# A change to a kernel

A Trainium2 kernel in raw Bass. Each change is traced through the code before it is run; then its result is given, and at the end why.

## The inputs

From the reference program:

~~~python
D_MODEL = 1024
BATCH = 1
SEQ = 256
DEPTH = 1
N_MIXERS = 2
ATT_HEADS = 8
ATT_HEAD_DIM = D_MODEL // ATT_HEADS
MOBA_BLOCK = 256
MOBA_TOPK = 3
MOBA_QUERY_CHUNK = 32
MLSTM_HEADS = 8
MLSTM_DV = D_MODEL // MLSTM_HEADS
MLSTM_DQK = MLSTM_DV // 2
MLSTM_CHUNK = 64
GATE_SOFTCAP = 15.0
D_FF = 4 * D_MODEL
RMS_EPS = 1e-6
N_ATTN_LAYERS = (DEPTH + N_MIXERS - 1) // N_MIXERS
N_MLSTM_LAYERS = DEPTH // N_MIXERS
DEPTH_2 = 2
N_A_LAYERS = DEPTH_2 // 2
N_B_LAYERS = DEPTH_2 - N_A_LAYERS
HGRN_EXPAND = 128
HGRN_HEADS = D_MODEL // HGRN_EXPAND
HGRN_DK = HGRN_EXPAND
HGRN_DV = D_MODEL // HGRN_HEADS
HGRN_D_KEY = HGRN_HEADS * HGRN_DK
HGRN_D_VAL = HGRN_HEADS * HGRN_DV
HGRN_CHUNK = 64
NSA_HEADS = 16
NSA_KV_HEADS = 4
NSA_GROUP = NSA_HEADS // NSA_KV_HEADS
NSA_HEAD_DIM = D_MODEL // NSA_HEADS
NSA_Q_WIDTH = NSA_HEADS * NSA_HEAD_DIM
N_BRANCH = 3
CMP_BLOCK = 32
CMP_STRIDE = 16
CMP_HIDDEN = 256
SEL_BLOCK = 64
N_SELECT = 16
WINDOW = 512
Q_BLOCK = 128
ROPE_THETA = 10000.0
def setup_inputs(seed=0):
    out = dict(first_inputs(seed))
    for name, value in second_inputs(seed + 1).items():
        if name != "x":
            out[name + "_2"] = value
    return out
def setup_inputs(seed=0):
    import zlib
    import numpy as np
    out = dict(_drawn_inputs(seed))
    spreads = {}
    factors = {'ada_b_2': 3.36,
     'norm_mix_2': 8.0,
     'norm_ffn_2': 8.0,
     'hgrn_out_norm_2': 8.0,
     'kv_ada_b_2': 8.0,
     'kv_norm_2': 28.311,
     'nsa_k_norm_2': 28.271,
     'cmp_pos_2': 34.426,
     'nsa_q_norm_2': 28.24}
    for name, (base, spread) in spreads.items():
        noise = np.random.default_rng([zlib.crc32(name.encode()), seed]).standard_normal(out[name].shape)
        drawn = base * np.exp(spread * noise) if base else spread * noise
        out[name] = __import__('jax').numpy.asarray(drawn.astype(out[name].dtype))
    for name, factor in factors.items():
        out[name] = (out[name] * factor).astype(out[name].dtype)
    return out
~~~

## The kernel

This version passes the check below. Parts that the changes do not touch are left out, as marked.

~~~python
from contextlib import ExitStack
import numpy as np
import concourse.bass as bass
from concourse import mybir
F32 = mybir.dt.float32
F32R = mybir.dt.float32r
BF16 = mybir.dt.bfloat16
ALU = mybir.AluOpType
ACT = mybir.ActivationFunctionType
AX = mybir.AxisListType.X
P = 128
T = 256
TT = T // P
D = 1024
KD = D // P
# ... lines 16 to 29 left out
Q_QKV = 0
Q_WO = Q_QKV + N_QKV
# ... lines 32 to 49 left out
A_QKV = 0
A_WO = A_QKV + N_QKV
# ... lines 52 to 59 left out
VR = {"mix_pre": 0, "ffn_pre": 8, "mix2": 16, "ffn2": 32, "kvn": 48, "c": 56, "pos": 64}
def constants():
    t = np.arange(P)
    ident = np.eye(P, dtype=np.float32)
# ... lines 64 to 105 left out
def build(nc, a, out):
    with ExitStack() as ctx:
        def sb(name, shape, dt=F32):
            return ctx.enter_context(nc.sbuf_tensor(name, shape, dt))
        def sem(name):
            return ctx.enter_context(nc.semaphore(name))
# ... lines 112 to 120 left out
        res = sb("res", [P, TT, D])
        gain_b = sb("gain_b", [P, D])
        small = sb("small", [P, SMALL_W])
        vcol = sb("vcol", [P, 96])
        bcol = sb("bcol", [P, 4 * M_END])
        adacol = sb("adacol", [P, 4 * M_END])
        gs = sb("gs", [P, KD])
# ... lines 128 to 132 left out
        rstd = stat[:, 2:4]
# ... lines 134 to 136 left out
        identb = sb("identb", [P, P], BF16)
        causb = sb("causb", [P, 384], BF16)
        AR = 16592
        arena = sb("arena", [P, AR])
        psum = ctx.enter_context(nc.psum_tensor("psum", [P, 8, 512], F32))
# ... lines 142 to 144 left out
        ident = cst("ident")
# ... lines 146 to 155 left out
        vrow1 = area(11600, P)
        vrow2 = area(11728, P)
# ... lines 158 to 160 left out
        qkv = area(0, TT, 3 * D)
# ... lines 162 to 166 left out
        relu = area(0, TT, 512)
# ... lines 168 to 233 left out
        raw_full = [sem(f"raw_full{s}") for s in range(4)]
        hi_ready = [sem(f"hi_ready{s}") for s in range(4)]
        lo_ready = [sem(f"lo_ready{s}") for s in range(4)]
        used = [sem(f"used{s}") for s in range(4)]
        ada_full = [sem(f"ada_full{s}") for s in range(2)]
# ... lines 239 to 244 stand in the diff
        aff_ready = sem("aff_ready")
        p_sq, p_rstd, p_res = [sem("p_" + s) for s in ("sq", "rstd", "res")]
        evac_a, evac_d = sem("evac_a"), sem("evac_d")
        acc_done = sem("acc_done")
        act_done, gate_done, h_turned, h_sq, h_hi, h_lo = [sem(s) for s in ("act_done", "gate_done", "h_turned", "h_sq", "h_hi", "h_lo")]
        bg_turned, bg_saved = sem("bg_turned"), sem("bg_saved")
        a_qk, a_qks, a_s, a_m, a_e, a_pt, a_pts, a_o, a_os = [sem("a_" + s) for s in ("qk", "qks", "s", "m", "e", "pt", "pts", "o", "os")]
        t_turned, t_hi, t_x = sem("t_turned"), sem("t_hi"), sem("t_x")
        lev_in, onb_in, dist_in, bias_ready = sem("lev_in"), sem("onb_in"), sem("dist_in"), sem("bias_ready")
        g_d, g_f = sem("g_d"), sem("g_f")
        r_qk, r_qks, r_e, r_ee, r_z, r_k, r_s, r_am, r_o, r_os = [
            sem("r_" + s) for s in ("qk", "qks", "e", "ee", "z", "k", "s", "am", "o", "os")]
        r_k7, r_c, r_cs = sem("r_k7"), sem("r_c"), sem("r_cs")
        g_hi, g_lo, ml_ready, am_clear = sem("g_hi"), sem("g_lo"), sem("ml_ready"), sem("am_clear")
        r_ms, r_rs, r_n = sem("r_ms"), sem("r_rs"), sem("r_n")
        nsa_in, knb_in = sem("nsa_in"), sem("knb_in")
        dve, actc, poolc = sem("dve_chain"), sem("act_chain"), sem("pool_chain")
        k_ = {n: sem("k_" + n) for n in ("even", "evens", "wgh", "wgl", "flat", "hid", "hidst", "hidT", "hids", "kc", "kcs", "sq", "rs", "kcd", "kct", "kcts",
                                         "vb", "vbs", "krope", "kT", "kTs", "g", "gts", "gT", "gs", "gm", "qsq", "ksq", "qT", "qTs", "qr0", "qr1", "qrT", "qrTs",
                                         "cs", "cm", "ce", "cp", "cT", "cTs", "co", "cos", "tables", "clear", "free", "mask")}
        w_s, w_m, w_e, w_pt, w_pts, w_o, w_os, w_sum, v_one = [sem("w_" + s) for s in ("s", "m", "e", "pt", "pts", "o", "os", "sum", "one")]
        out_done = sem("out_done")
# ... lines 267 to 271 left out
        UNITS = 2 * NH // 2
# ... lines 273 to 293 left out
        def _(sp):
            def free_slot(s, n):
                if isinstance(n, int) and n == Q_CMP + 1:
                    sp.wait_ge(used[s], n)
                elif not isinstance(n, int) or n > 0:
                    wait(sp, hi_ready[s], n)
                    wait(sp, lo_ready[s], n)
            def wide(w, s, n, nb, width=512):
# ... lines 302 to 304 left out
                sp.dma_start(dst, v[:, :, bass.ds(nb * width, width)]).then_inc(raw_full[s], 32)
            def deep(w, s, n, g, kt=2):
# ... lines 307 to 309 left out
                sp.dma_start(dst, v[:, bass.ds(g * kt, kt), :]).then_inc(raw_full[s], 32)
            def gated(w, s, n, fb):
# ... lines 312 to 314 left out
                sp.dma_start(dst[:, :, 0:256], v[:, :, bass.ds(fb * 256, 256)]).then_inc(raw_full[s], 16)
                sp.dma_start(dst[:, :, 256:512], v[:, :, bass.ds(fb * 256 + FFN, 256)]).then_inc(raw_full[s], 16)
            def pair(w, s, n, c0, c1):
# ... lines 318 to 320 left out
                sp.dma_start(dst[:, :, 0:256], v[:, :, bass.ds(c0, 256)]).then_inc(raw_full[s], 16)
                sp.dma_start(dst[:, :, 256:512], v[:, :, bass.ds(c1, 256)]).then_inc(raw_full[s], 16)
            def ada(w, half, m, nb):
                if not isinstance(m, int) or m > 0:
                    sp.wait_ge(ada_used[half], m)
                v = w.rearrange("(h kt p) n -> h p kt n", h=2, p=P)[half]
                dst = adaw[:, half, :].rearrange("p (k n) -> p k n", k=4)
                sp.dma_start(dst, v[:, :, bass.ds(nb * 512, 512)]).then_inc(ada_full[half], 16)
            def ada_block(m, half):
                w, m0 = (a["kv_ada_w_2"], M_KV) if M_KV <= m < M_L3 else (a["ada_w_2"][m // 6 if m < M_KV else 3], 6 * (m // 6) if m < M_KV else M_L3)
                ada(w, half, m, m - m0)
# ... lines 332 to 347 stand in the diff
            sp.dma_start(dist, a["k_dist"]).then_inc(dist_in, 16)
            for t in range(1, N_QKV + 1):
                for s in range(4):
                    if t < N_QKV:
                        wide(w, s, t + Q_QKV, 2 * t + s // 2)
                    else:
                        deep(a["attn_w_o"][0], s, Q_WO, s)
# ... lines 355 to 414 left out
            sp.wait_ge(r_c, HH)
# ... lines 416 to 452 left out
            for i in range(TT):
                sp.wait_ge(p_res, 11 + i)
                sp.dma_start(out[0].rearrange("(i p) d -> p i d", p=P)[:, i, :], res[:, i, :]).then_inc(out_done, 16)
            sp.wait_ge(out_done, 32)
        @block.gpsimd
        def _(pool):
            gp = nc.gpsimd
            chain = Chain(pool, poolc)
# ... lines 461 to 463 left out
            pool.nop().then_inc(ones_set, 1)
# ... lines 465 to 467 left out
            def norm(j, i):
                pool.wait_ge(n_sq, 2 * j + i + 1)
                rsqrt(ss[:, i:i + 1], rstd[:, i:i + 1], stat[:, 40 + i:41 + i], mhalf[:, 0:1], 1.0 / D, n_rstd)
            def norms(j):
                for i in range(TT):
                    norm(j, i)
            def post(k, i):
                pool.wait_ge(p_sq, 2 * k + i + 1)
                rsqrt(stat[:, 36 + i:37 + i], stat[:, 38 + i:39 + i], stat[:, 42 + i:43 + i], mhalf[:, 0:1], 1.0 / D, p_rstd)
# ... lines 477 to 479 left out
                x = [hs4[:, w, :, 2 * p:2 * p + 2] for w in range(3)]
                rsqrt(x[0], x[1], x[2], mhalf[:, 0:4].rearrange("p (i h) -> p i h", i=TT), 1.0 / DK, r_rs)
            norms(0)
            gp.dma_start(onb[:], a["hgrn_out_norm_2"][0].partition_broadcast(P)).then_inc(onb_in, 16)
# ... lines 484 to 490 stand in the diff
            post(1, 1)
            norms(2)
            pool.wait_ge(p_res, 4)
            gp.dma_start(lev, a["k_levels"]).then_inc(lev_in, 16)
            pool.wait_ge(n_x, 12)
# ... lines 496 to 499 left out
            for n in range(2 * HH):
# ... lines 501 to 507 left out
                gp.tensor_tensor(ke[i][:, 0:NL - 1, :], ee[i][:, 0:NL - 1, :], kT.unsqueeze(1).to_broadcast([P, NL - 1, P]),
                                 ALU.mult).then_inc(r_k, 1)
                if i == 0:
                    gp.tensor_tensor(ke7[h % 2], ee[0][:, NL, :], kT, ALU.mult).then_inc(r_k7, 1)
# ... lines 512 to 533 left out
            pool.wait_ge(n_x, 24)
            gp.dma_start(w2s, a["cmp_w2_2"].rearrange("j (h p) d -> p j h d", p=P)).then_inc(nsa_in, 16)
            gp.tensor_tensor(kcg, knb[:, 0, :], knb[:, 3, :], ALU.mult).then_inc(k_["clear"], 1)
            pool.wait_ge(evac_a, G_KV)
            pool.wait_ge(evac_d, G_KV)
# ... lines 539 to 542 left out
            gp.tensor_tensor(nqr[:, 1], nqr[:, 1], nst[:, 112:128].unsqueeze(2).to_broadcast([P, NH, DN]), ALU.mult).then_inc(k_["qr1"], 1)
            pool.wait_ge(k_["evens"], 1)
            for j in range(2):
                for g in range(2):
                    pos = vcol[:, VR["pos"] + 16 * j + 8 * g:VR["pos"] + 16 * j + 8 * g + 8]
# ... lines 548 to 555 left out
            pool.wait_ge(k_["gs"], 1)
# ... lines 557 to 567 left out
            for u in range(UNITS):
                g, b, hq, bank = unit(u)
# ... lines 570 to 578 left out
        def _(act):
            sc = nc.scalar
            chain = Chain(act, actc)
            unsent = [0] * 4
            def split(s, n, width=2048):
                act.wait_ge(raw_full[s], 32 * n + (32 - 32 * unsent[s]))
                if not isinstance(n, int) or n > 0:
                    act.wait_ge(used[s], n)
                sc.copy(whi[:, s, 0:width], raw[:, s, 0:width]).then_inc(hi_ready[s], 1)
            def norm_square(j, i):
                act.wait_ge(p_res, 2 * (j - 1) + i + 1)
                sc.activation(y[:, i, :], res[:, i, :], ACT.Square, accum_out=ss[:, i:i + 1]).then_inc(n_sq, 1)
            def norm_high(k, i):
                for g in range(2):
                    act.wait_ge(n_affine, 4 * k + 2 * i + g + 1)
                    c = slice(i * P, (i + 1) * P)
                    sc.copy(xhi[:, 4 * g:4 * g + 4, c], xf[:, 4 * g:4 * g + 4, c]).then_inc(n_hi, 1)
            def post(k, i):
                if i == 0:
                    act.wait_ge(acc_done, k + 1)
                else:
                    act.wait_ge(used[3], ACC_END[k] + 1)
                sc.activation(junk[:, i, :], psum[:, 2 * i:2 * i + 2, :].rearrange("p b n -> p (b n)"), ACT.Square,
                              accum_out=stat[:, 36 + i:37 + i]).then_inc(p_sq, 1)
            def turn_high(k, b):
                act.wait_ge(t_turned, 4 * k + b + 1)
                sc.copy(xhi[:, 2 * b:2 * b + 2, :], psum[:, 4 + b, :].rearrange("p (k t) -> p k t", k=2)).then_inc(t_hi, 1)
            def turn(k):
                for b in range(4):
                    turn_high(k, b)
# ... lines 609 to 625 stand in the diff
            sc.copy(distb, dist[:, 0:384])
            sc.copy(causb[:], dist[:, 384:768])
            sc.copy(identb[:], ident)
            for h in range(H1):
                ins = sc.mul(slopeb[:, h, :], ident, 2.0 ** -(8.0 * (h + 1) / H1))
            ins.then_inc(bias_ready, 1)
            act.wait_ge(bias_ready, 1)
# ... lines 633 to 639 stand in the diff
                    act.wait_ge(a_qk, h + 1)
                    if h >= 2:
                        act.wait_ge(a_s, h - 1)
                    sc.mul(qkT[:, h % 2, 0:T], psum[:, h % 2, 0:T], DH1 ** -0.5)
                    sc.copy(qkT[:, h % 2, T:2 * T], psum[:, h % 2, T:2 * T]).then_inc(a_qks, 1)
# ... lines 645 to 649 left out
                    m = st1[:, g % 2, :]
                    sc.activation(pb1[:, g % 2, 0:P], psum[:, 2 + g % 2, 0:P], ACT.Exp, bias=m[:, 0:1], accum_out=m[:, 2:3])
                    sc.activation(pb1[:, g % 2, P:384], psum[:, 2 + g % 2, P:384], ACT.Exp, bias=m[:, 1:2],
                                  accum_out=m[:, 3:4]).then_inc(a_e, 1)
            turn(0)
# ... lines 655 to 670 stand in the diff
                    act.wait_ge(h_turned, 2 * t + b + 1)
                    sc.activation(sq[:, 2 * b:2 * b + 2, :], psum[:, 6 + b, :].rearrange("p (k t) -> p k t", k=2),
                                  ACT.Square).then_inc(h_sq, 1)
                    act.wait_ge(h_sq, 2 * t + b + 1)
                    if last and b == 1:
                        act.wait_ge(used[3], t + Q_FF1)
                    sc.copy(hhi[:, 2 * b:2 * b + 2, :], sq[:, 2 * b:2 * b + 2, :]).then_inc(h_hi, 1)
# ... lines 678 to 691 left out
            def act_of(t):
                sec = HIN_ORDER[t]
                act.wait_ge(evac_d, G_HIN + 2 * t + 2)
                act.wait_ge(evac_a, G_HIN + 2 * t + 2)
                x = hin[:, sec, :, :]
                if sec == 1:
# ... lines 698 to 700 left out
                    sc.activation(hk, x, ACT.Sigmoid, scale=-1.0).then_inc(g_f, 1)
                elif sec != 2:
                    sc.activation(x, x, ACT.Silu).then_inc(g_f, 1)
            def qk_save(h):
# ... lines 705 to 707 left out
                sc.copy(qkTh[h % 2].rearrange("p j t -> p (j t)"), psum[:, 6, :]).then_inc(r_qks, 1)
# ... lines 709 to 717 left out
            for t, sec in enumerate(HIN_ORDER):
                last = t == N_HIN - 1
                for p in range(2):
# ... lines 721 to 727 left out
                    if p == 0 and t == 2:
                        act.wait_ge(g_d, 1)
                        sc.copy(g0hi, hin[:, 1, :, 0:DK]).then_inc(g_hi, 1)
# ... lines 731 to 734 left out
                if t == 0:
                    act.wait_ge(lev_in, 16)
                    act.wait_ge(h_lo, 2 * N_FF1)
                    act.wait_ge(used[3], Q_HIN)
                    sc.copy(MLr, ML[:, 0:NL + 1, :].rearrange("p l t -> p (l t)"))
                    sc.copy(MLx, ML[:, NL + 1, :]).then_inc(ml_ready, 1)
            act.wait_ge(used[3], Q_HOUT)
            def gates_high(b):
                sc.copy(ghi[:, :, b * 256:(b + 1) * 256], hin[:, 1, :, b * 256:(b + 1) * 256]).then_inc(g_hi, 1)
            def cross_save(h):
                act.wait_ge(r_c, h + 1)
                wait(act, r_o, h)
                sc.copy(am[h % 2][:, 2, :], psum[:, 7, 0:P]).then_inc(r_cs, 1)
# ... lines 748 to 831 left out
            sc.copy(maskb, cst("cmask").rearrange("p (i c) -> p i c", i=TT)).then_inc(k_["mask"], 1)
# ... lines 833 to 835 left out
            def turned_save(src, dst, b0=0):
                for b in range(4):
                    act.wait_ge(k_[src], b + 1)
                    sc.copy(dst[:, 2 * b:2 * b + 2, :],
                            psum[:, 4 + b, :].rearrange("p (k t) -> p k t", k=2)).then_inc(k_[src + "s"], 1)
# ... lines 841 to 843 left out
            sc.copy(kt2.rearrange("p j h m -> p j (h m)"), psum[:, 4:6, :]).then_inc(k_["evens"], 1)
            evac(Q_KVA, 1, kkf[:, 0, :])
            act.wait_ge(evac_a, G_KV + 2)
            act.wait_ge(evac_d, G_KV + 2)
# ... lines 848 to 851 left out
            act.wait_ge(used[1], Q_KVB + 1)
            sc.copy(vaug[:, 0, :, :, 0:DN].rearrange("p b h d -> p (b h) d"), psum[:, 0, :].rearrange("p (x d) -> p x d", d=DN)).then_inc(evac_a, 1)
# ... lines 854 to 860 left out
            for s in (2, 3):
                act.nop().then_inc(hi_ready[s], 1)
                unsent[s] = 1
            for s in range(4):
                act.nop().then_inc(hi_ready[s], 1)
            def weights(u):
                g, b, hq, bank = unit(u)
# ... lines 868 to 875 left out
            def weights_save(u):
                g, b, hq, bank = unit(u)
# ... lines 878 to 880 left out
                sc.copy(pT2[u % 2], psum[:, bank:bank + 2, 0:384]).then_inc(w_pts, 1)
            weights(0)
            for w in range(1, UNITS + 1):
# ... lines 884 to 886 left out
                if w == 1:
                    act.wait_ge(k_["hidT"], 1)
                    sc.copy(hid, psum[:, 7, 0:256].rearrange("p (h c) -> p h c", h=2)[:, :, 0:124]).then_inc(k_["hids"], 1)
# ... lines 890 to 896 left out
                elif w == 13:
                    act.wait_ge(k_["cT"], 1)
                    sc.copy(pcT.rearrange("p j t -> p (j t)"), psum[:, 7, :]).then_inc(k_["cTs"], 1)
# ... lines 900 to 909 left out
        def _(v):
            ve = nc.vector
            chain = Chain(v, dve)
            def split(s, n, width=2048):
                v.wait_ge(hi_ready[s], n + 1)
                ve.tensor_tensor(wlo[:, s, 0:width], raw[:, s, 0:width], whi[:, s, 0:width].bitcast(F32),
                                 ALU.subtract).then_inc(lo_ready[s], 1)
# ... lines 917 to 932 left out
            def ada_save(m, bank=7):
                v.wait_ge(ada_turned, m + 1)
                ve.tensor_copy(adacol[:, bass.ds(m * 4, 4)], psum[:, bank, 0:4]).then_inc(ada_saved, 1)
            def mods(key, gain, upto, n=24):
                c = LCOL[key]
                v.wait_ge(ada_saved, upto)
                v.wait_ge(vec_saved, 2)
                ve.tensor_tensor(adacol[:, c:c + n], adacol[:, c:c + n], bcol[:, c:c + n], ALU.add).then_inc(aff_ready, 1)
                v.wait_ge(aff_ready, ("order", 0, 1, "kv", 2, 3).index(key))
                affine_cols(c, gain)
            def affine_cols(c, gain):
                chain(ve.tensor_copy(sh[:], adacol[:, c:c + 8]))
# ... lines 945 to 950 stand in the diff
                affine(k, j, i, 1, shift)
                low(k, i, 0)
                low(k, i, 1)
            def affine(k, j, i, g, shift=True):
                v.wait_ge(n_turned, 4 * j + 2 * i + g + 1)
                for q in range(4):
                    kt = 4 * g + q
                    src = psum[:, 4 + 2 * i + g, q * P:(q + 1) * P]
                    dst = xf[:, kt, i * P:(i + 1) * P]
                    if shift:
                        ins = ve.tensor_scalar(dst, src, gs[:, kt:kt + 1], sh[:, kt:kt + 1], ALU.mult, ALU.add)
                    else:
                        ins = ve.tensor_scalar(dst, src, gs[:, kt:kt + 1], None, ALU.mult)
                ins.then_inc(n_affine, 1)
            def low(k, i, g):
                v.wait_ge(n_hi, 4 * k + 2 * i + g + 1)
                c = slice(i * P, (i + 1) * P)
                ve.tensor_tensor(xlo[:, 4 * g:4 * g + 4, c], xf[:, 4 * g:4 * g + 4, c],
                                 xhi[:, 4 * g:4 * g + 4, c].bitcast(F32), ALU.subtract).then_inc(n_x, 1)
# ... lines 970 to 976 left out
            def evac(n, p, dst):
                v.wait_ge(used[2 * p + 1], n + 1)
                ve.tensor_copy(dst, psum[:, 2 * p + 1, 0:dst.shape[-1]]).then_inc(evac_d, 1)
            def gained(k, i):
# ... lines 981 to 986 left out
                else:
                    v.wait_ge(used[3], ACC_END[k] + 1)
# ... lines 989 to 991 left out
                chain(ve.tensor_tensor(y[:, i, :], acc, gain_b[:], ALU.mult))
            def residual(k, i):
                gained(k, i)
                if k < 2:
                    v.wait_ge(p_rstd, 2 * k + i + 1)
                    ve.scalar_tensor_tensor(res[:, i, :], y[:, i, :], stat[:, 38 + i:39 + i], res[:, i, :],
                                            ALU.mult, ALU.add).then_inc(p_res, 1)
                else:
                    ve.tensor_tensor(res[:, i, :], res[:, i, :], y[:, i, :], ALU.add).then_inc(p_res, 1)
# ... lines 1001 to 1013 stand in the diff
                for p in range(2):
# ... lines 1015 to 1021 stand in the diff
                ada_save(t)
            qkv_step(0)
            with v.Fori(1, N_QKV) as t:
                qkv_step(t)
            for h in range(H1 + 3):
# ... lines 1027 to 1044 left out
                if 3 <= h:
# ... lines 1046 to 1049 left out
                    for i in range(TT):
                        ins = ve.tensor_scalar(ob1[:, i, g * DH1:(g + 1) * DH1], psum[:, 6 + g % 2, i * P:(i + 1) * P],
                                               m[:, 4 + i:5 + i], None, ALU.mult)
                    ins.then_inc(a_os, 1)
            turn(0)
            ada(A_WO, 0)
            ada(A_WO, 1)
            chain(ve.tensor_copy(gs[:], vcol[:, 8:16]))
            split(0, Q_FF1)
# ... lines 1059 to 1068 stand in the diff
                if prior is not None:
                    ada_save(prior)
                if m is not None:
                    ada(m, 0)
                    ada(m, 1)
                split(1, t + (Q_FF1 + 1))
                if m is not None:
                    ada_save(m)
                if more is not None:
# ... lines 1078 to 1102 left out
            def q_part(n):
# ... lines 1104 to 1110 left out
                ve.tensor_tensor(qe[i][h % 2][:, 0:w, :], ee[i][:, 0:w, :], psum[:, 6, i * P:(i + 1) * P].unsqueeze(1)
                                 .to_broadcast([P, w, P]), ALU.mult).then_inc(r_z, 1)
# ... lines 1113 to 1148 left out
            def pick(h):
# ... lines 1150 to 1153 left out
                for l, m in enumerate(LEVELS[1:]):
                    src = s2[:, :, 64 + 64 * l:128 + 64 * l].rearrange("p i (j r) -> p i j r", r=m)
# ... lines 1156 to 1291 left out
            ve.tensor_tensor(nkd.rearrange("p i b h r d -> p (i b h) r d"), kr.rearrange("p x h d -> p (x h) d").unsqueeze(2).to_broadcast([P, 16, 2, DN]),
                             nst[:, 32:48].unsqueeze(2).unsqueeze(3).to_broadcast([P, 16, 2, DN]), ALU.mult).then_inc(k_["krope"], 1)
            v.wait_ge(used[1], Q_KVB + 1)
            ve.tensor_copy(vaug[:, 1, :, :, 0:DN].rearrange("p b h d -> p (b h) d"), psum[:, 1, :].rearrange("p (x d) -> p x d", d=DN)).then_inc(evac_d, 1)
            v.wait_ge(k_["hid"], 1)
            for s in (2, 3):
                v.nop().then_inc(lo_ready[s], 1)
            for s in range(4):
                v.nop().then_inc(lo_ready[s], 1)
            gate_save(2, 0)
            def maxima(u):
                g, b, hq, bank = unit(u)
# ... lines 1304 to 1308 left out
                ve.tensor_reduce(m[:, :, 1], psum[:, bank:bank + 2, P:384], AX, ALU.max, negate=True).then_inc(w_m, 1)
            def scaled(u):
                g, b, hq, bank = unit(u)
# ... lines 1312 to 1321 left out
                ve.tensor_tensor(dst, o[:, :, :, 0:DN], r.unsqueeze(3).to_broadcast([P, TT, 2, DN]), ALU.mult).then_inc(w_os, 1)
            ng = nst[:, 128:160]
            def compressed(w):
# ... lines 1325 to 1352 left out
                elif w == 11:
# ... lines 1354 to 1358 left out
                    ve.tensor_tensor(pc, pc, ng.unsqueeze(2).to_broadcast([P, TT * NH, 16]), ALU.mult).then_inc(k_["cp"], 1)
# ... lines 1360 to 1363 left out
                elif w in (UNITS - 1, UNITS):
                    i = w - (UNITS - 1)
                    bank = unit(UNITS - 3 + i)[3]
# ... lines 1367 to 1370 left out
                    ve.tensor_tensor(o, o, psum[:, bank:bank + 2, :].rearrange("p x (j n) -> p x j n", j=2), ALU.add).then_inc(k_["cos"], 1)
# ... lines 1372 to 1391 left out
        def _(pe):
            te = nc.tensor
            def mm(dst, lhsT, rhs, start=True, stop=True, open_=False):
                return te.matmul(dst, lhsT, rhs, start=start, stop=stop, skip_group_check=open_)
            def three(dst, lhi, llo, s, c0, n, start, stop, open_=False):
                wh, wl = whi[:, s, c0:c0 + n], wlo[:, s, c0:c0 + n]
                mm(dst, lhi, wh, start, False, open_)
# ... lines 1399 to 1410 stand in the diff
                        kt = 2 * b + q
                        ins = te.transpose(psum[:, 4 + b, q * T + i * P:q * T + (i + 1) * P], x[:, i, kt * P:(kt + 1) * P], ident)
                ins.then_inc(t_turned, 1)
            def turn(k, x):
                for b in range(4):
                    turn_part(b, x)
            def item_ready(s, n):
                pe.wait_ge(lo_ready[s], n + 1)
            def project(n, g, width=512, fresh=None, between=None):
                for p in range(2):
                    if not isinstance(g, int) or g >= 2:
                        pe.wait_ge(evac_a, g + p - 1)
                        pe.wait_ge(evac_d, g + p - 1)
                    for half in range(2):
                        s = 2 * p + half
                        item_ready(s, n)
                        for i in range(TT):
                            if fresh is not None and p == 0:
                                pe.wait_ge(n_x, 4 * fresh + 2 * i + half + 1)
                            project_part(n, p, half, i, width)
                    if p == 0 and between is not None:
                        between()
            def project_part(n, p, half, i, width=512):
                s = 2 * p + half
                for k in range(4):
                    kt = 4 * half + k
                    ins = three(psum[:, 2 * p + i, 0:width], xhi[:, kt, i * P:(i + 1) * P], xlo[:, kt, i * P:(i + 1) * P],
                                s, k * width, width, kt == 0, kt == KD - 1)
                if i == TT - 1:
# ... lines 1440 to 1446 stand in the diff
                        pe.wait_ge(n_x, 4 * fresh + 2 * i + half + 1)
                        project_part(n, 0, half, i, width)
                        if i == 0 and half == 0:
                            norm(j, 1)
                for half in range(2):
# ... lines 1452 to 1462 stand in the diff
                                        s, k * D + f * 512, 512, kt == 0, kt == KD - 1)
                    if i == 1:
                        ins.then_inc(used[s], 1)
                    elif s == 3:
                        ins.then_inc(acc_done, 1)
                part(0, 0)
                part(0, 1)
                if late is not None:
                    late(2)
                part(1, 0)
                if late is not None:
                    late(3)
                part(1, 1)
                if gated is not None:
                    gate(gated, 0)
                if m is not None:
                    pe.wait_ge(t_x, 4 * turned + 4)
                    ada(m)
                for i in range(TT):
                    part(2, i)
                    part(3, i)
            def ada(m, bank=7):
                pe.wait_ge(ada_used[1], m + 1)
                for c in range(4):
                    for z in (0, 64):
                        ins = mm(psum[z:z + 64, bank, c:c + 1], adaacc[:, c * P + z:c * P + z + 64], ones[:])
                ins.then_inc(ada_turned, 1)
            def gate(key, k, bank=4):
                pe.wait_ge(aff_ready, ("order", 0, 1, "kv", 2, 3).index(key))
                wait(pe, bg_saved, k)
                for kt in range(KD):
                    c = LCOL[key] + 16 + kt
                    ins = mm(psum[:, bank + kt // 4, (kt % 4) * P:(kt % 4 + 1) * P], adacol[:, c:c + 1].to_broadcast([P, P]), ident)
                ins.then_inc(bg_turned, 1)
            def open_acc():
# ... lines 1498 to 1511 stand in the diff
                pe.wait_ge(ada_saved, t + A_QKV)
                ada(t + A_QKV)
            pe.wait_ge(bias_ready, 1)
            pe.wait_ge(evac_a, G_HIN)
            pe.wait_ge(evac_d, G_HIN)
            for h in range(H1 + 3):
# ... lines 1518 to 1525 left out
                if 1 <= h <= H1:
# ... lines 1527 to 1533 left out
                    mm(psum[:, 2 + g % 2, P:384], x[:, P:T], x[:, T:2 * T], False, True, True).then_inc(a_s, 1)
# ... lines 1535 to 1542 left out
                if 3 <= h:
# ... lines 1544 to 1546 left out
                        pe.wait_ge(a_os, g - 1)
                    o = psum[:, 6 + g % 2, :]
                    vv = qkv[:, :, 2 * D + g * DH1:2 * D + (g + 1) * DH1]
                    mm(o[:, 0:P], pT1[:, g % 2, 0:P], vv[:, 0, :])
                    mm(o[:, P:T], pT1[:, g % 2, P:T], vv[:, 0, :], True, False)
# ... lines 1552 to 1558 stand in the diff
                    ins = three(psum[:, bank + i, :], xhi[:, kt, i * P:(i + 1) * P], xlo[:, kt, i * P:(i + 1) * P],
                                s, k * 512, 512, kt == 0, kt == KD - 1)
# ... lines 1561 to 1567 stand in the diff
                for i in range(TT):
                    for s in range(2):
                        item_ready(s, n)
                        pe.wait_ge(n_x, 4 * fresh + 2 * i + s + 1)
                        up_part(n, s, i, 0)
                        if i == 0 and s == 0:
                            norm(j, 1)
            def up(n, slots=(0, 1)):
                for s in slots:
                    item_ready(s, n)
                    for i in range(TT):
                        up_part(n, s, i, 4)
            def down(n, kts, last=False, slots=(2, 3), h0=0):
                for s in slots:
                    item_ready(s, n)
                    for i in range(TT):
                        for f in range(2):
                            for k in range(kts):
                                kt = kts * (s - 2) + k
# ... lines 1587 to 1591 left out
                    ins.then_inc(used[s], 1)
            def hidden1(t, saved):
                pe.wait_ge(act_done, 2 * t + 2)
                for b in range(2):
                    if b == 1:
                        pe.wait_ge(ada_saved, saved)
                    for q in range(2):
                        for i in range(TT):
                            kt = 2 * b + q
# ... lines 1601 to 1666 left out
            pe.wait_ge(evac_a, G_Q - 1)
            pe.wait_ge(evac_d, G_Q - 1)
            exponents(1)
            pe.wait_ge(evac_a, G_Q)
            pe.wait_ge(evac_d, G_Q)
# ... lines 1672 to 1788 left out
            def turned(src, dst):
# ... lines 1790 to 1831 left out
            pe.wait_ge(evac_a, G_KV + 2)
            pe.wait_ge(evac_d, G_KV + 2)
# ... lines 1834 to 1836 left out
            for k in range(16):
                for j in range(2):
# ... lines 1839 to 1841 left out
                    if k % 8 == 7:
                        ins.then_inc(used[s], 1)
            pe.wait_ge(used[1], Q_CMP + 1)
            for s in (2, 3):
                pe.nop().then_inc(used[s], 1)
            pe.nop().then_inc(k_["hid"], 1)
            pe.wait_ge(evac_a, G_END)
            pe.wait_ge(evac_d, G_END)
            gate(2, 2, 0)
            def heads_scores(u):
                g, b, hq, bank = unit(u)
# ... lines 1853 to 1868 left out
            def weights_turn(u):
                g, b, hq, bank = unit(u)
# ... lines 1871 to 1875 left out
            def values(u):
                g, b, hq, bank = unit(u)
# ... lines 1878 to 1886 left out
            def compressed(w):
# ... lines 1888 to 1904 left out
                elif w == 6:
                    pe.wait_ge(k_["vbs"], 1)
                    pe.wait_ge(k_["kcd"], 1)
                    te.transpose(psum[:, 7, 128:188], kcd[0:60, :, :].rearrange("p j d -> p (j d)"), ident[0:60, 0:60]).then_inc(k_["kct"], 1)
# ... lines 1909 to 1926 left out
                elif w in (UNITS - 1, UNITS):
                    i = w - (UNITS - 1)
                    bank = unit(UNITS - 3 + i)[3]
                    pe.wait_ge(k_["cTs"], 1)
                    pe.wait_ge(w_pts, UNITS - 2 + i)
                    for j in range(2):
                        for x in range(2):
                            r = slice(64 * x, 64 * x + 64)
                            ins = mm(psum[:, bank + x, j * T:(j + 1) * T], pcT[r, 2 * i + j, :],
# ... lines 1936 to 1939 left out
            for w in range(UNITS + 2):
                if 1 <= w <= UNITS:
                    weights_turn(w - 1)
                if w + 1 < UNITS:
                    heads_scores(w + 1)
# ... lines 1945 to 1950 stand in the diff
            mlp2(Q_F2B, HT_F2B, 2 * N_FF2, 5, 6, 3, 3)
_INS = ["x", "norm_mix_pre", "norm_mix_post", "norm_ffn_pre", "norm_ffn_post", "w_up", "w_down", "attn_w_qkv", "attn_w_o",
        "c_2", "ada_w_2", "ada_b_2", "norm_mix_2", "norm_ffn_2", "hgrn_w_in_2", "hgrn_out_norm_2", "hgrn_w_out_2",
        "kv_ada_w_2", "kv_ada_b_2", "kv_norm_2", "nsa_w_kv_2", "nsa_k_norm_2", "cmp_pos_2", "cmp_w1_2", "cmp_w2_2",
# ... lines 1955 to 1968 left out
~~~

## The check

Each version is built for the chip and then run in the instruction-level simulator with its race detector on. The run must end, and the outputs must be finite and agree with the reference within bounds. A version can fail by a data race, a semaphore race, a deadlock, NaN or inf, wrong values, a read of memory that it has not written, or a refusal by the build. The simulator fills memory that was never written with NaN and refuses most reads of bytes that still belong to an earlier tile.

## Change 1, to the kernel above

~~~diff
--- before.py
+++ after.py
@@ -239,6 +239,7 @@
         ada_used = [sem(f"ada_used{s}") for s in range(2)]
         ada_step, ada_turned, ada_saved = sem("ada_step"), sem("ada_turned"), sem("ada_saved")
         consts_in, x_in, vec_in = sem("consts_in"), [sem(f"x_in{i}") for i in range(TT)], sem("vec_in")
+        mix_in, mix_turned, gs_ready = sem("mix_in"), sem("mix_turned"), sem("gs_ready")
         vec_turned, vec_saved, c_ready, ones_set = sem("vec_turned"), sem("vec_saved"), sem("c_ready"), sem("ones_set")
         gain_in = sem("gain_in")
         n_sq, n_rstd, n_y, n_turned, n_affine, n_hi, n_x = [sem("n_" + s) for s in ("sq", "rstd", "y", "turned", "affine", "hi", "x")]
@@ -332,16 +333,8 @@
             sp.dma_start(small[:], a["k_small"]).then_inc(consts_in, 16)
             for i in range(TT):
                 sp.dma_start(res[:, i, :], a["x"][0].rearrange("(i p) d -> p i d", p=P)[:, i, :]).then_inc(x_in[i], 16)
-            for name, src in (("mix_pre", a["norm_mix_pre"]), ("ffn_pre", a["norm_ffn_pre"]), ("mix2", a["norm_mix_2"]),
-                              ("ffn2", a["norm_ffn_2"]), ("c", a["c_2"])):
-                r = src.rearrange("l (k p) -> (l k) p", p=P)
-                sp.dma_start(vrow1[VR[name]:VR[name] + r.shape[0], :], r).then_inc(vec_in, 16)
-            sp.dma_start(vrow1[VR["kvn"]:VR["kvn"] + 8, :], a["kv_norm_2"].rearrange("(k p) -> k p", p=P)).then_inc(vec_in, 16)
-            sp.dma_start(vrow1[VR["pos"]:VR["pos"] + 32, :],
-                         a["cmp_pos_2"].rearrange("j (a r) d -> (j a) (r d)", r=2)).then_inc(vec_in, 16)
-            sp.dma_start(vrow2[0:72, :], a["ada_b_2"][0:3].rearrange("l (k p) -> (l k) p", p=P)).then_inc(vec_in, 16)
-            sp.dma_start(vrow2[72:88, :], a["kv_ada_b_2"].rearrange("(k p) -> k p", p=P)).then_inc(vec_in, 16)
-            sp.dma_start(vrow2[88:112, :], a["ada_b_2"][3:4].rearrange("l (k p) -> (l k) p", p=P)).then_inc(vec_in, 16)
+            r = a["norm_mix_pre"].rearrange("l (k p) -> (l k) p", p=P)
+            sp.dma_start(vrow1[0:8, :], r).then_inc(mix_in, 16)
             w = a["attn_w_qkv"][0]
             for s in range(4):
                 wide(w, s, 0, s // 2)
@@ -484,7 +477,7 @@
             gp.dma_start(gain_b[:], a["norm_mix_post"][0].partition_broadcast(P)).then_inc(gain_in, 16)
             for i in range(TT):
                 post(0, i)
-                norm(1, i)
+            norms(1)
             pool.wait_ge(p_res, 2)
             gp.dma_start(gain_b[:], a["norm_ffn_post"][0].partition_broadcast(P)).then_inc(gain_in, 16)
             post(1, 0)
@@ -609,17 +602,27 @@
             def evac(n, p, dst):
                 act.wait_ge(used[2 * p + 1], n + 1)
                 sc.copy(dst, psum[:, 2 * p, 0:dst.shape[-1]]).then_inc(evac_a, 1)
+            for name, src in (("ffn_pre", a["norm_ffn_pre"]), ("mix2", a["norm_mix_2"]), ("ffn2", a["norm_ffn_2"]), ("c", a["c_2"])):
+                r = src.rearrange("l (k p) -> (l k) p", p=P)
+                sc.dma_start(vrow1[VR[name]:VR[name] + r.shape[0], :], r).then_inc(vec_in, 16)
+            sc.dma_start(vrow1[VR["kvn"]:VR["kvn"] + 8, :], a["kv_norm_2"].rearrange("(k p) -> k p", p=P)).then_inc(vec_in, 16)
+            sc.dma_start(vrow1[VR["pos"]:VR["pos"] + 32, :],
+                         a["cmp_pos_2"].rearrange("j (a r) d -> (j a) (r d)", r=2)).then_inc(vec_in, 16)
+            sc.dma_start(vrow2[0:72, :], a["ada_b_2"][0:3].rearrange("l (k p) -> (l k) p", p=P)).then_inc(vec_in, 16)
+            sc.dma_start(vrow2[72:88, :], a["kv_ada_b_2"].rearrange("(k p) -> k p", p=P)).then_inc(vec_in, 16)
+            sc.dma_start(vrow2[88:112, :], a["ada_b_2"][3:4].rearrange("l (k p) -> (l k) p", p=P)).then_inc(vec_in, 16)
+            split(0, Q_QKV)
+            norm_high(0, 0)
+            split(1, Q_QKV)
+            norm_high(0, 1)
+            act.wait_ge(vec_turned, 1)
+            sc.copy(vcol[:], psum[:, 2, 0:96]).then_inc(vec_saved, 1)
+            sc.copy(bcol[:], psum[:, 2, 128:128 + 112]).then_inc(vec_saved, 1)
+            for s in (2, 3):
+                split(s, Q_QKV)
             for i in range(TT):
                 act.wait_ge(x_in[i], 16)
                 sc.activation(y[:, i, :], res[:, i, :], ACT.Square, accum_out=ss[:, i:i + 1]).then_inc(n_sq, 1)
-            act.wait_ge(vec_turned, 1)
-            sc.copy(vcol[:], psum[:, 0, 0:96]).then_inc(vec_saved, 1)
-            sc.copy(bcol[:], psum[:, 0, 128:128 + 112]).then_inc(vec_saved, 1)
-            split(0, Q_QKV)
-            norm_high(0, 0)
-            norm_high(0, 1)
-            for s in (1, 2, 3):
-                split(s, Q_QKV)
             act.wait_ge(vec_saved, 1)
             sc.activation(cact[:], vcol[:, VR["c"]:VR["c"] + 8], ACT.Silu).then_inc(c_ready, 1)
             act.wait_ge(dist_in, 16)
@@ -633,7 +636,9 @@
             with act.Fori(0, N_QKV) as t:
                 for p in range(2):
                     split(2 * p, t + 1)
-                    evac(t + Q_QKV, p, qkv[:, 0, bass.ds(t * 1024 + p * 512, 512)])
+                    act.wait_ge(used[2 * p + 1], t + (Q_QKV + 1))
+                    act.wait_ge(n_rstd, 1)
+                    sc.mul(qkv[:, 0, bass.ds(t * 1024 + p * 512, 512)], psum[:, 2 * p, :], rstd[:, 0:1]).then_inc(evac_a, 1)
                     split(2 * p + 1, t + 1)
             for h in range(H1 + 1):
                 if h < H1:
@@ -655,16 +660,17 @@
             split(0, Q_FF1)
             split(1, Q_FF1)
             post(0, 0)
+            norm_high(1, 0)
+            post(0, 1)
             norm_square(1, 0)
-            post(0, 1)
+            norm_high(1, 1)
             norm_square(1, 1)
-            norm_high(1, 0)
-            norm_high(1, 1)
             def mlp1(t, first=False, last=False):
                 split(0, t + (Q_FF1 + 1))
                 act.wait_ge(used[1], t + (Q_FF1 + 1))
                 for i in range(TT):
-                    sc.activation(relu[:, i, :], psum[:, (0 if first else 4) + i, :], ACT.Relu).then_inc(act_done, 1)
+                    act.wait_ge(n_rstd, 2 + i + 1)
+                    sc.activation(relu[:, i, :], psum[:, (0 if first else 4) + i, :], ACT.Relu, scale=rstd[:, i:i + 1]).then_inc(act_done, 1)
                 split(1, t + (Q_FF1 + 1))
                 split(2, t + Q_FF1)
                 for b in range(2):
@@ -945,6 +951,7 @@
                 chain(ve.scalar_tensor_tensor(gs[:], adacol[:, c + 8:c + 16], 1.0, vcol[:, gain:gain + 8], ALU.add, ALU.mult))
             def norm_scale(j, i):
                 v.wait_ge(n_rstd, 2 * j + i + 1)
+                v.wait_ge(n_sq, 2 * j + i + 1)
                 ve.tensor_scalar(y[:, i, :], res[:, i, :], rstd[:, i:i + 1], None, ALU.mult).then_inc(n_y, 1)
             def normed_tile(k, j, i, shift=True):
                 affine(k, j, i, 0, shift)
@@ -1001,13 +1008,17 @@
             def gate_save(k, bank=4):
                 v.wait_ge(bg_turned, k + 1)
                 ve.tensor_copy(gain_b[:, :], psum[:, bank:bank + 2, :].rearrange("p b n -> p (b n)")).then_inc(bg_saved, 1)
-            v.wait_ge(vec_saved, 1)
-            chain(ve.tensor_copy(gs[:], vcol[:, 0:8]))
-            norm_scale(0, 0)
-            norm_scale(0, 1)
-            normed_tile(0, 0, 0, False)
+            v.wait_ge(mix_turned, 1)
+            chain(ve.tensor_copy(gs[:], psum[:, 0, 0:8]))
+            v.nop().then_inc(gs_ready, 1)
+            affine(0, 0, 0, 0, False)
+            affine(0, 0, 0, 1, False)
+            split(0, Q_QKV)
+            low(0, 0, 0)
+            low(0, 0, 1)
+            split(1, Q_QKV)
             normed_tile(0, 0, 1, False)
-            for s in range(4):
+            for s in (2, 3):
                 split(s, Q_QKV)
             v.wait_ge(c_ready, 1)
             def qkv_step(t):
@@ -1015,7 +1026,10 @@
                     split(2 * p, t + 1)
                     if p == 0:
                         ada(t, 0)
-                    evac(t + Q_QKV, p, qkv[:, 1, bass.ds(t * 1024 + p * 512, 512)])
+                    v.wait_ge(used[2 * p + 1], t + (Q_QKV + 1))
+                    v.wait_ge(n_rstd, 2)
+                    ve.tensor_scalar(qkv[:, 1, bass.ds(t * 1024 + p * 512, 512)], psum[:, 2 * p + 1, :], rstd[:, 1:2], None,
+                                     ALU.mult).then_inc(evac_d, 1)
                     split(2 * p + 1, t + 1)
                     if p == 0:
                         ada(t, 1)
@@ -1059,10 +1073,8 @@
             ada_save(A_WO)
             split(1, Q_FF1)
             residual(0, 0)
-            norm_scale(1, 0)
+            normed_tile(1, 1, 0, False)
             residual(0, 1)
-            normed_tile(1, 1, 0, False)
-            norm_scale(1, 1)
             normed_tile(1, 1, 1, False)
             def mlp1(t, m=None, prior=None, more=None):
                 split(0, t + (Q_FF1 + 1))
@@ -1399,12 +1411,21 @@
                 mm(dst, lhi, wl, False, False, open_)
                 return mm(dst, llo, wh, False, stop, open_)
             def norm(j, i):
-                pe.wait_ge(n_y, 2 * j + i + 1)
+                if j == 0:
+                    pe.wait_ge(x_in[i], 16)
+                elif j == 1:
+                    pe.wait_ge(p_res, i + 1)
+                else:
+                    pe.wait_ge(n_y, 2 * (j - 2) + i + 1)
+                x = y if j > 1 else res
                 for kt in range(KD):
                     g, q = kt // 4, kt % 4
-                    ins = te.transpose(psum[:, 4 + 2 * i + g, q * P:(q + 1) * P], y[:, i, kt * P:(kt + 1) * P], ident)
+                    ins = te.transpose(psum[:, 4 + 2 * i + g, q * P:(q + 1) * P], x[:, i, kt * P:(kt + 1) * P], ident)
                     if q == 3:
                         ins.then_inc(n_turned, 1)
+            def keep(n, bank):
+                for _ in range(n):
+                    mm(psum[:, bank, 0:384], identb[:], causb[:])
             def turn_part(b, x):
                 for q in range(2):
                     for i in range(TT):
@@ -1440,7 +1461,9 @@
                     ins.then_inc(used[s], 1)
                 return ins
             def project_tiles(n, j, fresh, width=512):
+                keep(28, 6)
                 norm(j, 0)
+                keep(12, 6)
                 for i in range(TT):
                     for half in range(2):
                         item_ready(half, n)
@@ -1452,11 +1475,13 @@
                     item_ready(2 + half, n)
                     for i in range(TT):
                         project_part(n, 1, half, i, width)
-            def accumulate(n, turned, m=None, gated=None, late=None):
+            def accumulate(n, turned, m=None, gated=None, late=None, next_norm=None):
                 def part(s, i):
                     item_ready(s, n)
                     pe.wait_ge(t_x, 4 * turned + s + 1)
                     for f in range(2):
+                        if f == 1 and i == 1 and s == 3 and next_norm is not None:
+                            norm(next_norm, 0)
                         for k in range(2):
                             kt = 2 * s + k
                             ins = three(psum[:, 2 * i + f, :], xhi[:, kt, i * P:(i + 1) * P], xlo[:, kt, i * P:(i + 1) * P],
@@ -1498,14 +1523,25 @@
                 for b in range(4):
                     mm(psum[:, b, :], zrow[0:1, 0:P], zrow[0:1, :], True, False, True)
             pe.wait_ge(consts_in, 16)
-            pe.wait_ge(vec_in, 16 * 10)
-            te.transpose(psum[:, 0, 0:96], vrow1[0:96, :], ident[0:96, 0:96])
-            te.transpose(psum[:, 0, 128:240], vrow2[0:112, :], ident[0:112, 0:112]).then_inc(vec_turned, 1)
+            norm(0, 0)
+            pe.wait_ge(mix_in, 16)
+            te.transpose(psum[:, 0, 0:8], vrow1[0:8, :], ident[0:8, 0:8]).then_inc(mix_turned, 1)
+            norm(0, 1)
+            pe.wait_ge(vec_in, 16 * 9)
+            te.transpose(psum[:, 2, 0:96], vrow1[0:96, :], ident[0:96, 0:96])
+            te.transpose(psum[:, 2, 128:240], vrow2[0:112, :], ident[0:112, 0:112]).then_inc(vec_turned, 1)
+            pe.wait_ge(gs_ready, 1)
+            for i in range(TT):
+                for half in range(2):
+                    item_ready(half, Q_QKV)
+                    pe.wait_ge(n_x, 2 * i + half + 1)
+                    project_part(Q_QKV, 0, half, i)
+            pe.wait_ge(vec_saved, 2)
+            for half in range(2):
+                item_ready(2 + half, Q_QKV)
+                for i in range(TT):
+                    project_part(Q_QKV, 1, half, i)
             pe.wait_ge(ones_set, 1)
-            norm(0, 0)
-            norm(0, 1)
-            pe.wait_ge(vec_saved, 2)
-            project(Q_QKV, 0, fresh=0)
             ada(A_QKV)
             with pe.Fori(1, N_QKV) as t:
                 project(t + Q_QKV, 2 * t)
@@ -1552,7 +1588,7 @@
                     mm(o[:, P:T], pT1[:, g % 2, T:384], vv[:, 1, :], False, True).then_inc(a_o, 1)
             pe.wait_ge(a_os, H1)
             turn(0, ob1)
-            accumulate(Q_WO, 0, A_WO)
+            accumulate(Q_WO, 0, A_WO, next_norm=1)
             def up_part(n, s, i, bank):
                 for k in range(4):
                     kt = 4 * s + k
@@ -1561,7 +1597,10 @@
                 if i == 1:
                     ins.then_inc(used[s], 1)
             def up_tiles(n, j, fresh, gated=None, gates=0):
-                norm(j, 0)
+                if j > 1:
+                    norm(j, 0)
+                if gated is None:
+                    keep(20, 6)
                 if gated is not None:
                     pe.wait_ge(p_res, 2 * j)
                     gate(gated, gates, 2)
@@ -1945,6 +1984,7 @@
                 compressed(w)
                 if w >= 2:
                     values(w - 2)
+            keep(10, 7)
             pe.wait_ge(w_sum, 2 * NKV)
             turn(2, ob2.rearrange("p i h d -> p i (h d)"))
             accumulate(Q_NOUT, 2)
~~~

### Trace

1. Hunks in order.
 - Three semaphores are added: `mix_in`, `mix_turned`, `gs_ready`.
 - SP now loads only `vrow1[0:8]`.
 - Pool runs `norms(1)` after both `post(0, i)`.
 - ACT issues nine vector DMAs, reorders its start (vector copies from PSUM bank 2), scales the QKV evacuation by `rstd[:, 0:1]`, reorders the second norm, and scales Relu by `rstd[:, i:i + 1]`.
 - DVE adds an `n_sq` wait, takes `gs` from bank 0, drops `norm_scale` for j = 0 and 1, and scales by `rstd[:, 1:2]`.
 - PE transposes `res` for j < 2, gains `keep` (banks 6 and 7), nests `norm(1, 0)` in `accumulate`, and reorders its start.

2. Semaphore total. The printed lists add up to about 153 names before and 156 after. The Trainium skill gives 256 on the core, of which some are reserved, so there is likely room.

3. Vector loads. ACT issues four in the loop, then `kvn`, `pos` and three into `vrow2`: nine, matching `vec_in, 16 * 9`. Rows: ffn_pre 8, mix2 16, ffn2 32, kvn 48, c 56 and pos 64 to 95; SP gives 0 to 7. PE waits `mix_in` and then `vec_in` before `vrow1[0:96, :]`, so every row has a writer. The target is bank 2. ACT copies from it, and `pe.wait_ge(vec_saved, 2)` precedes the bank 2 and 3 projections.

4. Bank 0 at the start. PE writes `psum[:, 0, 0:8]`. DVE waits `mix_turned` and copies to `gs` under `chain`, then a nop raises `gs_ready`. Can the nop overtake the copy? The skill's PSUM page warns that a nop does not signal completion of earlier engine work. `Chain` is not printed; its use here, around results read by the next instruction (`gs` by `affine`), requires it to wait for the instruction it wraps. In addition, PE waits `n_x >= 1` before the first projection. That value comes from `low(0, 0, 0)`, behind `affine`, which reads the copied `gs`. The bank is therefore free twice over.

5. Start-up waits by hand.
 - PE: `norm(0,0)` on `x_in[0]`, the mix transpose, `norm(0,1)`, vector transposes, `gs_ready`, then projections on `n_x` 1, 2, 3, 4.
 - DVE: two affines (`n_turned` 1, 2), `split(0)`, two lows, `split(1)`, affines (3, 4), lows, `split(2)`, `split(3)`.
 - ACT: `split(0)`, `norm_high(0,0)` on `n_affine` 1, 2, `split(1)`, `norm_high(0,1)` on 3, 4, then `vec_turned`.
 - DVE's `split(1)` needs ACT's `split(1)`, which needs only affines 1 and 2. PE reaches `vec_turned` without help from either engine. No cycle appears.

6. Scaling of QKV. ACT's Squares come later but before the loop; Pool's `norms(0)` needs only `n_sq` 1 and 2. ACT waits `n_rstd` 1 and DVE waits 2. Tokens lie on partitions in both operands, so a `[P, 1]` scale commutes with the projection and `gs`. `vcol` is no longer waited on directly by DVE, but `c_ready` follows `vec_saved`, so `vcol[:, 8:16]` is written in time.

7. Counts. `n_y` is no longer raised for j = 0 and 1, and PE uses `2 * (j - 2) + i + 1`; `norm_scale(2, 0)` gives 1, as needed. `n_turned` still rises by two per tile, so `affine(1, 1, 0, 0)` waits 5, which is correct. No printed wait elsewhere uses `n_y`.

8. `norm(1, 0)` inside `part(3, 1)` at f = 1. It waits `p_res` 1. Does that wait on PE work not yet issued? `acc_done` is raised by `part(3, 0)`, already issued. ACT's `split(0)` and `split(1)` for Q_FF1 need `used` from `part(0,1)` and `part(1,1)`, also done. `ada_save(A_WO)` follows PE's `ada(m)`, issued before. ACT `post(0,0)`, Pool `post(0,0)` and DVE `residual(0,0)` then supply `p_res` 1. It closes.

9. Overwriting operands still in use. `norm_high(1, 0)` writes `xhi` columns 0 to 127, while the remaining f = 1 matmuls read columns 128 to 255. All i = 0 matmuls precede the transposes, and the skill's TensorE page says matmuls complete in program order; `n_turned` orders the writers behind them. `xlo` follows the same argument. Transposes go to banks 4 and 5, whose attention readers are finished by the `t_x` waits; the open sum is in bank 3.

10. Second tile. ACT runs `norm_high(1,0)`, `post(0,1)`, `norm_square(1,0)`, `norm_high(1,1)`. `post(0,1)` needs `used[3]` after f = 1, which PE reaches after the norm. Pool's `post(0,1)` precedes `norms(1)`, so `p_rstd` 2 arrives, then `p_res` 2, then PE's `norm(1,1)` after `up_part(n, 0, 0, 0)`. That part writes bank 0 after `n_x` 5, behind `residual(0,0)`. No cycle and no collision.

11. `rstd` and `y` reuse. Relu waits `n_rstd` 3 and 4. A positive scale passes through Relu and is present before the Square. `norms(2)` waits `n_sq` 5, which ACT raises after its Relus. `norm_square(1, i)` writes `y` after `p_res` i + 1, and `gained(1, i)` rewrites it only after a down projection that depends on later ACT work.

12. `keep`. `identb` and `causb` are written before `bias_ready`, which PE awaits before any `keep`; both are dedicated bf16 tensors. In `up_tiles`, bank 6 is clear of `turn` readers. In `project_tiles`, the preceding hidden turn's bank 6 is read by ACT's Square, ahead of `h_hi` and so ahead of the down matmuls. Bank 7 at the end was last seen holding `cT`, and PE waits `cTs` at `UNITS - 1`. An `ada` on bank 6 in left-out lines cannot be excluded.

13. Aliasing. DVE's `low(1, 0, g)` may now run beside ACT's `post(0, 1)` writing `junk[:, 1]`; where `junk` lies is left out. Likewise, early writes of `xf` and `whi` now precede the reading of `vrow1`. Nothing printed shows an overlap.

14. Weighing. No certain fault was found. The riskiest access is `norm_high(1, 0)` overwriting `xhi` during `accumulate`, closed by the placement `f == 1 and i == 1 and s == 3` together with `n_turned`. The remaining risk is a race through an unprinted alias or bank. The forecast is a pass.

Verdict before the run: it passes the check (chance of passing: 75 in 100).

### Result

The version passed the check. It also gave the right result on a Trainium2 chip.

## Why change 1 passed

A near version failed with a data race:

~~~text
PsumBankConflict: PSUM bank conflict (core 0): PE WRITE(psum) and the earlier DVE READ(psum) both use PSUM bank 5, partitions 0-31, and nothing orders them: the earlier instruction is DVE instruction #901 and engine PE is only synchronized with DVE instructions through #900.
Prior Instruction I-3602 : DVE TensorTensor wait:S[w_os]>=15 out=[dt.float32@arena_set+1024:[[16592, 128], [256, 2], [512, 2], [1, 256]]] in=[dt.float32@arena_set+1024:[[16592, 128], [256, 2], [512, 2], [1, 256]], dt.float32@psum_set+2048:[[4096, 128], [1, 1024]]] op=AluOpType.add  update:S[k_cos]++1
[cut]
~~~

From that version to this one:

~~~diff
--- before.py
+++ after.py
@@ -1985,5 +1985,5 @@
                 if w >= 2:
                     values(w - 2)
-            keep(10, 5)
+            keep(10, 7)
             pe.wait_ge(w_sum, 2 * NKV)
             turn(2, ob2.rearrange("p i h d -> p i (h d)"))
~~~

The place most easily broken is the new `keep(10, 7)`. It writes one PSUM bank before `pe.wait_ge(w_sum, 2 * NKV)`, while DVE may still be finishing the compressed branch.

The near version differed only in `keep(10, 5)`. Its message names PE's write and DVE #901, which raises `k_cos`. That instruction reads `psum_set+2048` for 1024 elements: at 512 per bank, banks 4 and 5. It is the printed `ve.tensor_tensor(o, o, psum[:, bank:bank + 2, :]...).then_inc(k_["cos"], 1)`, likely the last trip, with bank 4. PE knew DVE only through #900, and the printed `w_sum` wait comes after `keep`.

In bank 7 the last printed reader is ACT's `sc.copy(pcT..., psum[:, 7, :])`. PE executes `pe.wait_ge(k_["cTs"], 1)` inside `compressed(w)` at `w in (UNITS - 1, UNITS)`, ahead of `keep`. That wait orders the bank 7 write. The left-out lines could hold another reader; the passing run reported none.

The deciding rule is in the message and the Trainium skill's PSUM page: two engines on the same bank and quadrant need an ordering, whatever the data. The skill says such overlap raises `PSUM_COLLISION`; no chip run of the near version is shown.

The trace in hindsight. The forecast was right. Step 12 decided it: it took bank 7's last printed use and closed it with `cTs`, the choice the near run shows to matter. It did not look at banks 4 and 5, and step 14 named `norm_high(1, 0)` as riskiest instead.

One step is false. Step 5 says PE reaches `vec_turned` "without help from either engine": PE waits `vec_in` 144, and ACT's nine `sc.dma_start` calls raise it. ACT issues them before its first wait, so the conclusion stands. Step 6 also overstates that `vcol` is "no longer waited on directly by DVE": only the wait at the start is gone, and DVE's `mods` still has `v.wait_ge(vec_saved, 2)`; its point about `c_ready` holds.

Step 4 inferred `Chain` from its use. Steps 12 and 13 left open a possible `ada` on bank 6, the place of `junk`, and whether `xf` or `whi` shares bytes with `vrow1`; the pass shows no such fault in the simulator.

To carry over. When filler matmuls are added to keep TensorE busy, list the last reader of the chosen PSUM bank on every engine and find the TensorE wait on it that stands before the filler, not after.
